# Two-layer trunk of gated FFNs and a pooling, attention and recurrence mixer

A Trainium2 kernel in Tile, and a series of changes to it. Each change is traced through the code, then its result is given.

The kernel keeps a transposed activation `x` in eight SBUF tiles and runs FFN, mixer and FFN for each of two layers as a list of `units`. Each unit's weight block is loaded by DMA into a "raw" tile, split by ScalarE and VectorE into a float32r high part and low part, and multiplied on TensorE with three matmuls per product into a PSUM bank. Tiles come from tagged pools: 72 slots of tag "s", 3 of "raw", 2 of "pad" and 8 PSUM banks. Inside the mixer, the recurrence, pooling, score and attention-value work is cut into steps that `side.run` issues between units, paced by modelled engine clocks or forced when a later unit needs the result. Tile adds the semaphores; under `manual_schedule` the code's own issue order decides which tile asks for a slot when.

## The inputs

The reference program's inputs, by name, type and shape:

~~~text
x: float32 [1, 512, 1024]
ffn1_norm: float32 [2, 1024]
ffn1_w_in: float32 [2, 1024, 5632]
ffn1_w_out: float32 [2, 2816, 1024]
mix_norm: float32 [2, 1024]
w_in: float32 [2, 1024, 5376]
pool_w: float32 [2, 4, 64, 64]
pool_scale: float32 [2, 256]
attn_lambda: float32 [2, 4, 64]
attn_subln: float32 [2, 128]
lru_conv_w: float32 [2, 4, 256]
lru_conv_b: float32 [2, 256]
lru_w_a: float32 [2, 2, 4, 64, 64]
lru_b_a: float32 [2, 2, 256]
lru_w_x: float32 [2, 2, 4, 64, 64]
lru_b_x: float32 [2, 2, 256]
lru_lambda: float32 [2, 2, 256]
w_branch_pool: float32 [2, 256, 1024]
w_branch_attn: float32 [2, 512, 1024]
w_branch_lru: float32 [2, 256, 1024]
merge_bias: float32 [2, 3, 1024]
w_out: float32 [2, 1024, 1024]
ffn2_norm: float32 [2, 1024]
ffn2_w_in: float32 [2, 1024, 5632]
ffn2_w_out: float32 [2, 2816, 1024]
final_norm: float32 [1024]
~~~

## The kernel

This version passes the check below.

~~~python
import math
from contextlib import ExitStack
import concourse.bass as bass
import concourse.tile as tile
from concourse import mybir
from concourse._compat import with_exitstack
F32 = mybir.dt.float32
F32R = mybir.dt.float32r
AF = mybir.ActivationFunctionType
ALU = mybir.AluOpType
ADD, SUB, MUL, MAX, MIN = ALU.add, ALU.subtract, ALU.mult, ALU.max, ALU.min
PSUM = bass.MemoryType.PSUM
DEPTH = 2
D = 1024
S = 512
KD = D // 128
DFF = 2816
KF = DFF // 128
NH = 4
EPS = 1e-6
SUB_EPS = 1e-5
WINDOWS = (2, 4, 8, 16)
LAM_INIT = [0.8 - 0.6 * math.exp(-0.3 * l) for l in range(DEPTH)]
SLOPES = [2.0 ** (-2.0 * (h + 1)) for h in range(NH)]
OFF_P, OFF_Q, OFF_K, OFF_V, OFF_LX, OFF_LG, OFF_G = 0, 256, 768, 1280, 1792, 2048, 2304
PCOLS = {}
NP = 0
for _name, _n in [
    ("g1", 8), ("gm", 8), ("g2", 8), ("mb", 24), ("ba", 4), ("bx", 4), ("lam", 4), ("ps", 2),
    ("sub", 1), ("cw", 8), ("cb", 2), ("lp", 4),
]:
    PCOLS[_name] = (NP, _n)
    NP += _n
NPAR = DEPTH * NP + 8
C_ID, C_ONE, C_DIST, C_EDGE, C_INVW, C_EPS = 0, 128, 256, 256 + 896, 256 + 896 + 32, 256 + 896 + 34
NCST = C_EPS + 2
SLOTS = 72
LOOK = 2
AHEAD = 2.0
class Block:
    def __init__(self, load):
        self.load = load
        self.raw = None
class Counted:
    def __init__(self, eng, fixed, rate):
        self.eng, self.fixed, self.rate, self.t = eng, fixed, rate, 0.0
    def __getattr__(self, name):
        fn = getattr(self.eng, name)
        def call(*args, **kw):
            o = kw["out"] if "out" in kw else args[0]
            n = 1
            for d in o.shape[1:]:
                n *= d
            rate = self.rate
            if name in ("tensor_copy", "tensor_scalar"):
                rate *= 0.5
            if name == "matmul" and kw["rhs"].dtype == F32:
                rate *= 4.0
            self.t += self.fixed + n * rate
            return fn(*args, **kw)
        return call
class Unit:
    def __init__(self, block, view, mm, after, nk=8, cost=5.2, shape=None):
        self.block = block
        self.view = view
        self.mm = mm
        self.after = after
        self.nk = nk
        self.cost = cost
        self.shape = shape or [8, 128]
        self.hi = self.lo = None
        self.late = 0
@with_exitstack
def trunk_kernel(ctx, tc, xT, pm, cst, bd, f1i, f1o, win, wbp, wba, wbl, wout, f2i, f2o, out):
    nc = tc.nc
    V, A, PE, SP = Counted(nc.vector, 0.075, 0.00104), Counted(nc.scalar, 0.14, 0.00083), Counted(nc.tensor, 0.0, 0.00042), nc.sync
    cp_ = ctx.enter_context(tc.tile_pool(name="const", bufs=1))
    sp = ctx.enter_context(tc.tile_pool(name="slots", bufs=SLOTS))
    rp = ctx.enter_context(tc.tile_pool(name="raw", bufs=3))
    wp = ctx.enter_context(tc.tile_pool(name="whl", bufs=3))
    dp = ctx.enter_context(tc.tile_pool(name="pad", bufs=2))
    mp = ctx.enter_context(tc.tile_pool(name="small", bufs=24))
    pp = ctx.enter_context(tc.tile_pool(name="psum", bufs=8, space=PSUM))
    def slot(dt=F32, name="s"):
        return sp.tile([128, S], dt, tag="s", name=name)
    def bank(name="ps"):
        return pp.tile([128, S], F32, tag="ps", name=name)
    def small(n=1):
        return mp.tile([128, 4], F32, tag="m", name="m")[:, 0:n]
    def f(t):
        return t.bitcast(F32)
    def hilo(src, name):
        hi, lo = slot(F32R, name + "h"), slot(F32R, name + "l")
        A.activation(out=hi, in_=src, func=AF.Copy)
        V.tensor_tensor(out=lo, in0=src, in1=f(hi), op=SUB)
        return hi, lo
    def mm3(acc, wh, wl, zh, zl, first, last):
        PE.matmul(acc, lhsT=wh, rhs=zh, start=first, stop=False)
        PE.matmul(acc, lhsT=wh, rhs=zl, start=False, stop=False)
        PE.matmul(acc, lhsT=wl, rhs=zh, start=False, stop=last)
    par = cp_.tile([128, NPAR], F32, tag="par", name="par")
    cs = cp_.tile([128, NCST], F32, tag="cst", name="cst")
    hmb = cp_.tile([128, DEPTH * 24], F32, tag="hmb", name="hmb")
    hab = cp_.tile([128, DEPTH * 8], F32, tag="hab", name="hab")
    sp4 = cp_.tile([128, DEPTH * 4], F32, tag="sp4", name="sp4")
    nlam = cp_.tile([128, DEPTH], F32, tag="nlam", name="nlam")
    subg = cp_.tile([128, DEPTH], F32, tag="subg", name="subg")
    ident = cs[:, C_ID:C_ID + 128]
    ones = cs[:, C_ONE:C_ONE + 128]
    def pc(l, name, i):
        o = l * NP + PCOLS[name][0] + i
        return par[:, o:o + 1]
    def pcs(l, name):
        o = l * NP + PCOLS[name][0]
        return par[:, o:o + PCOLS[name][1]]
    x = [None] * KD
    st = {}
    def z_chunk(m, gain):
        zh, zl = slot(F32R, "zh"), slot(F32R, "zl")
        A.activation(out=zh, in_=x[m], func=AF.Copy, scale=gain(m))
        V.scalar_tensor_tensor(out=zl, in0=x[m], scalar=gain(m), in1=f(zh), op0=MUL, op1=SUB)
        st["z"][m] = (zh, zl)
        sq_chunk(m)
    def sq_chunk(m):
        if m == 0:
            st["acc"] = slot(name="acc")
            A.activation(out=st["acc"], in_=x[m], func=AF.Square)
        else:
            q = slot(name="sq")
            A.activation(out=q, in_=x[m], func=AF.Square)
            V.tensor_tensor(out=st["acc"], in0=st["acc"], in1=q, op=ADD)
    def rsqrt_newton(y0, m):
        t, r = slot(name="nt"), slot(name="r")
        V.tensor_tensor(out=t, in0=y0, in1=y0, op=MUL)
        V.scalar_tensor_tensor(out=t, in0=t, scalar=-0.5, in1=m, op0=MUL, op1=MUL)
        V.scalar_tensor_tensor(out=r, in0=t, scalar=1.5, in1=y0, op0=ADD, op1=MUL)
        return r
    def inv_rms(acc, n, eps, col):
        ps = bank("nrm")
        PE.matmul(ps, lhsT=ones, rhs=acc, start=True, stop=True)
        y0, m = slot(name="y0"), slot(name="m")
        A.activation(out=y0, in_=ps, func=AF.Abs_reciprocal_sqrt, scale=1.0 / n, bias=cs[:, C_EPS + col:C_EPS + col + 1])
        V.tensor_scalar(out=m, in0=ps, scalar1=1.0 / n, scalar2=eps, op0=MUL, op1=ADD)
        return rsqrt_newton(y0, m)
    def norm_R():
        st["R"] = inv_rms(st.pop("acc"), D, EPS, 0)
    units = []
    hooks = {}
    def add_hook(i, fn):
        hooks.setdefault(i, []).append(fn)
    def blk(pieces):
        def load(raw):
            for dst, src in pieces:
                SP.dma_start(out=dst(raw), in_=src)
        return Block(load)
    def cols_block(w, c0, n=256):
        return blk([(
            lambda raw: raw[:, 0:8 * n].rearrange("p (k f) -> p k f", f=n),
            w[:, c0:c0 + n].rearrange("(k p) f -> p k f", p=128),
        )])
    def col_view(s, n=256, k=8, c=128):
        return lambda raw: raw[:, 0:k * n].rearrange("p (k f) -> p k f", f=n)[:, :, s * c:(s + 1) * c]
    def zmm(get_bank, nk=KD, src="z"):
        def mm(u, k0, k1):
            if k0 == 0:
                get_bank(True)
            acc = get_bank(False)
            for k in range(k0, k1):
                zh, zl = st[src][k]
                mm3(acc, u.hi[:, k * 128:(k + 1) * 128], u.lo[:, k * 128:(k + 1) * 128], zh, zl, k == 0, k == nk - 1)
        return mm
    def new_bank_fn(box):
        def g(make):
            if make:
                box["ps"] = bank()
            return box["ps"]
        return g
    def ffn(l, wi, wo, next_gain, last):
        h = [None] * KF
        def pair(j, bg, bu, s):
            box, bx2 = {}, {}
            def after_gate():
                g, th = slot(name="g"), slot(name="th")
                V.tensor_tensor(out=g, in0=box["ps"], in1=st["R"], op=MUL)
                A.activation(out=th, in_=g, func=AF.Tanh, scale=0.5)
                V.scalar_tensor_tensor(out=g, in0=th, scalar=1.0, in1=g, op0=ADD, op1=MUL)
                V.tensor_tensor(out=g, in0=g, in1=st["R"], op=MUL)
                box["g"] = g
            def after_up():
                g = box["g"]
                V.tensor_tensor(out=g, in0=bx2["ps"], in1=g, op=MUL)
                h[j] = hilo(g, "h")
            units.append(Unit(bg, col_view(s), zmm(new_bank_fn(box)), after_gate))
            units.append(Unit(bu, col_view(s), zmm(new_bank_fn(bx2)), after_up))
        for jj in range(KF // 2):
            bg, bu = cols_block(wi, jj * 256), cols_block(wi, DFF + jj * 256)
            pair(2 * jj, bg, bu, 0)
            pair(2 * jj + 1, bg, bu, 1)
        kbs = [(0, 8), (8, 15), (15, KF)]
        for cg in range(4):
            blocks = []
            for k0, k1 in kbs:
                blocks.append(blk([(
                    lambda raw, n=k1 - k0: raw[:, 0:n * 256].rearrange("p (k f) -> p k f", f=256),
                    wo[k0 * 128:k1 * 128, cg * 256:(cg + 1) * 256].rearrange("(k p) f -> p k f", p=128),
                )]))
            boxes = [{}, {}]
            order = [(b, s) for b in range(3) for s in range(2)] if cg < 3 else [(b, s) for s in range(2) for b in range(3)]
            for b, s in order:
                k0, k1 = kbs[b]
                def mm(u, a0, a1, k0=k0, k1=k1, box=boxes[s]):
                    if k0 == 0:
                        box["ps"] = bank()
                    for k in range(k0, k1):
                        o = (k - k0) * 128
                        mm3(box["ps"], u.hi[:, o:o + 128], u.lo[:, o:o + 128], h[k][0], h[k][1], k == 0, k == KF - 1)
                def after(m=2 * cg + s, box=boxes[s], fin=b == 2):
                    if not fin:
                        return
                    if m == 0:
                        st["z"] = [None] * KD
                    V.scalar_tensor_tensor(out=x[m], in0=box["ps"], scalar=0.25, in1=x[m], op0=MUL, op1=ADD)
                    if last:
                        sq_chunk(m)
                    else:
                        z_chunk(m, next_gain)
                n = k1 - k0
                units.append(Unit(blocks[b], col_view(s, 256, n), mm, after, nk=n, cost=0.65 * n, shape=[n, 128]))
    def mixer(l, side):
        g = {}
        proj = lambda off, n=256: cols_block(win[l], off, n)
        def tile128(block, s, after):
            box = {}
            units.append(Unit(block, col_view(s), zmm(new_bank_fn(box)), lambda: after(box["ps"])))
        lx, xf = [None] * 2, [None] * 2
        lru = {}
        def after_lx(c):
            def fn(ps):
                lx[c] = slot(name="lx")
                V.tensor_tensor(out=lx[c], in0=ps, in1=st["R"], op=MUL)
                if c == 1:
                    side.add("lru", lru_steps())
            return fn
        def conv(c):
            t = slot(name="xf")
            A.activation(out=t, in_=lx[c], func=AF.Identity, scale=pc(l, "cw", 2 * 2 + c), bias=pc(l, "cb", c))
            for j, (o0, o1, i0) in ((0, (2, S, 0)), (1, (1, S, 0)), (3, (0, S - 1, 1))):
                V.scalar_tensor_tensor(
                    out=t[:, o0:o1], in0=lx[c][:, i0:i0 + o1 - o0], scalar=pc(l, "cw", 2 * j + c), in1=t[:, o0:o1], op0=MUL, op1=ADD)
            xf[c] = t
            lx[c] = None
        def lru_gate(d, c):
            e = d * 2 + c
            r, i = bank("r"), bank("i")
            PE.matmul(r, lhsT=g["bd"][:, e * 128:(e + 1) * 128], rhs=xf[c], start=True, stop=True)
            PE.matmul(i, lhsT=g["bd"][:, (4 + e) * 128:(5 + e) * 128], rhs=xf[c], start=True, stop=True)
            th, a, t, ix = slot(name="thr"), slot(name="a"), slot(name="tl"), slot(name="ix")
            A.activation(out=th, in_=r, func=AF.Tanh, scale=0.5, bias=hab[:, l * 8 + e:l * 8 + e + 1])
            A.activation(out=ix, in_=i, func=AF.Tanh, scale=0.5, bias=hab[:, l * 8 + 4 + e:l * 8 + 5 + e])
            sc = sp4[:, l * 4 + e:l * 4 + e + 1]
            A.activation(out=a, in_=th, func=AF.Exp, scale=sc, bias=sc)
            A.activation(out=t, in_=th, func=AF.Tanh, scale=sc, bias=sc)
            A.activation(out=th, in_=a, func=AF.Square)
            V.scalar_tensor_tensor(out=ix, in0=ix, scalar=1.0, in1=xf[c], op0=ADD, op1=MUL)
            V.scalar_tensor_tensor(out=t, in0=th, scalar=1.0, in1=t, op0=ADD, op1=MUL)
            V.tensor_scalar(out=t, in0=t, scalar1=-1.0, scalar2=1e-26, op0=MUL, op1=MAX)
            lru[d, c] = (a, t, ix)
        def lru_root():
            for key in [k for k in lru if k[0] != "h"]:
                a, m, ix = lru[key]
                y0 = slot(name="y0")
                A.activation(out=y0, in_=m, func=AF.Abs_reciprocal_sqrt)
                lru[key] = (a, m, ix, y0)
        def lru_scan(d, c):
            a, m, ix, y0 = lru.pop((d, c))
            V.tensor_tensor(out=m, in0=m, in1=y0, op=MUL)
            V.tensor_tensor(out=y0, in0=m, in1=y0, op=MUL)
            V.tensor_scalar(out=y0, in0=y0, scalar1=-0.25, scalar2=0.75, op0=MUL, op1=ADD)
            V.tensor_tensor(out=m, in0=m, in1=y0, op=MUL)
            V.tensor_tensor(out=m, in0=m, in1=ix, op=MUL)
            hh = slot(name="hs")
            if d == 0:
                V.tensor_tensor_scan(out=hh, data0=a, data1=m, initial=0.0, op0=MUL, op1=ADD)
            else:
                V.tensor_tensor_scan(out=hh[:, ::-1], data0=a[:, ::-1], data1=m[:, ::-1], initial=0.0, op0=MUL, op1=ADD)
            lru["h", d, c] = hh
        def lru_out(c):
            hs = lru.pop(("h", 0, c))
            V.tensor_tensor(out=hs, in0=hs, in1=lru.pop(("h", 1, c)), op=ADD)
            V.scalar_tensor_tensor(out=hs, in0=hs, scalar=0.5, in1=g.pop(("gelu", c)), op0=MUL, op1=MUL)
            g["lru", c] = hilo(hs, "lr")
        def lru_steps():
            yield 2.2, lambda: conv(0)
            yield 2.2, lambda: conv(1)
            for c in range(2):
                for d in range(2):
                    yield 1.8, lambda d=d, c=c: lru_gate(d, c)
                yield 0.1, lru_root
                for d in range(2):
                    yield 3.6, lambda d=d, c=c: lru_scan(d, c)
            while ("gelu", 1) not in g:
                yield None, None
            for c in range(2):
                yield 2.0, lambda c=c: lru_out(c)
        def after_lg(c):
            def fn(ps):
                t, q = slot(name="lg"), slot(name="lq")
                V.tensor_tensor(out=t, in0=ps, in1=st["R"], op=MUL)
                A.activation(out=q, in_=t, func=AF.Square)
                k = math.sqrt(2.0 / math.pi)
                V.tensor_scalar(out=q, in0=q, scalar1=0.044715 * k, scalar2=k, op0=MUL, op1=ADD)
                V.tensor_tensor(out=q, in0=q, in1=t, op=MUL)
                A.activation(out=q, in_=q, func=AF.Tanh)
                V.scalar_tensor_tensor(out=t, in0=q, scalar=1.0, in1=t, op0=ADD, op1=MUL)
                g["gelu", c] = t
            return fn
        pads = {}
        def after_p(c):
            def fn(ps):
                P = dp.tile([128, 544], F32, tag="pad", name="pad")
                V.memset(P[:, 0:16], 0.0)
                V.memset(P[:, 528:544], 0.0)
                V.tensor_tensor(out=P[:, 16:528], in0=ps, in1=st["R"], op=MUL)
                pads[c] = P
                if c == 0:
                    side.add("pool", pool_steps())
            return fn
        def pool_win(c):
            P = pads.pop(c)
            W, o = dp.tile([128, 544], F32, tag="pad", name="padw"), slot(name="pw")
            tt = lambda out_, i0, i1: V.tensor_tensor(out=out_, in0=i0, in1=i1, op=ADD)
            if c == 0:
                tt(o[0:64], P[0:64, 15:527], P[0:64, 16:528])
                tt(W[64:128, 0:543], P[64:128, 0:543], P[64:128, 1:544])
                tt(o[64:128], W[64:128, 14:526], W[64:128, 16:528])
            else:
                tt(W[:, 0:543], P[:, 0:543], P[:, 1:544])
                tt(W[:, 0:541], W[:, 0:541], W[:, 2:543])
                tt(o[0:64], W[0:64, 12:524], W[0:64, 16:528])
                tt(W[64:128, 0:537], W[64:128, 0:537], W[64:128, 4:541])
                tt(o[64:128], W[64:128, 8:520], W[64:128, 16:528])
            e0 = C_EDGE + c * 16
            for t0, k in ((0, 0), (S - 8, 8)):
                V.tensor_tensor(out=o[:, t0:t0 + 8], in0=o[:, t0:t0 + 8], in1=cs[:, e0 + k:e0 + k + 8], op=MUL)
            V.scalar_tensor_tensor(out=o, in0=o, scalar=cs[:, C_INVW + c:C_INVW + c + 1], in1=P[:, 16:528], op0=MUL, op1=SUB)
            g["pw", c] = o
        def pool_mm(c):
            ps = bank("pool")
            PE.matmul(ps, lhsT=g["bd"][:, (8 + c) * 128:(9 + c) * 128], rhs=g.pop(("pw", c)), start=True, stop=True)
            hi, lo = slot(F32R, "ph"), slot(F32R, "pl")
            A.activation(out=hi, in_=ps, func=AF.Copy, scale=pc(l, "ps", c))
            V.scalar_tensor_tensor(out=lo, in0=ps, scalar=pc(l, "ps", c), in1=f(hi), op0=MUL, op1=SUB)
            g["pool", c] = (hi, lo)
        def pool_steps():
            for c in range(2):
                while c not in pads:
                    yield None, None
                yield 3.5, lambda c=c: pool_win(c)
            for c in range(2):
                yield 0.7, lambda c=c: pool_mm(c)
        vt, qk = [None] * 4, {}
        def v_rows(box):
            ps = bank("rt")
            for t in range(4):
                PE.transpose(ps[:, t * 128:(t + 1) * 128], st["R"][:, t * 128:(t + 1) * 128], ident)
            rc = small(4)
            V.tensor_copy(out=rc, in_=ps.rearrange("p (t c) -> p t c", c=128)[:, :, 0:1].rearrange("p t c -> p (t c)"))
            box["rc"] = rc
        def v_units():
            box = {}
            for q in range(2):
                b = blk([(
                    lambda raw: raw.rearrange("p (k f) -> p k f", f=512),
                    win[l][q * 512:(q + 1) * 512, OFF_V:OFF_V + 512].rearrange("(k p) f -> p k f", p=128),
                )])
                for s in range(2):
                    def mm(u, a0, a1, kk=q * 4 + s * 2):
                        if kk == 0:
                            box["ps"] = [bank("v") for _ in range(4)]
                        for t in range(4):
                            for k in (kk, kk + 1):
                                zh, zl = st["z"][k]
                                o = (k - kk) * 512
                                wh, wl = u.hi[:, o:o + 512], u.lo[:, o:o + 512]
                                th, tl = zh[:, t * 128:(t + 1) * 128], zl[:, t * 128:(t + 1) * 128]
                                acc = box["ps"][t]
                                PE.matmul(acc, lhsT=th, rhs=wh, start=k == 0, stop=False)
                                PE.matmul(acc, lhsT=th, rhs=wl, start=False, stop=False)
                                PE.matmul(acc, lhsT=tl, rhs=wh, start=False, stop=k == KD - 1)
                    def after(q=q, s=s):
                        if (q, s) == (0, 0):
                            v_rows(box)
                        if (q, s) != (1, 1):
                            return
                        for t in range(4):
                            hi, lo = slot(F32R, "vh"), slot(F32R, "vl")
                            rc = box["rc"][:, t:t + 1]
                            A.activation(out=hi, in_=box["ps"][t], func=AF.Copy, scale=rc)
                            V.scalar_tensor_tensor(out=lo, in0=box["ps"][t], scalar=rc, in1=f(hi), op0=MUL, op1=SUB)
                            vt[t] = (hi, lo)
                    units.append(Unit(
                        b, lambda raw, s=s: raw.rearrange("p (k f) -> p k f", f=512)[:, 2 * s:2 * s + 2, :],
                        mm, after, shape=[2, 512]))
        def after_q(h):
            def fn(ps):
                t = slot(name="q")
                V.scalar_tensor_tensor(out=t, in0=ps, scalar=-0.125 / SLOPES[h], in1=st["R"], op0=MUL, op1=MUL)
                qa = [slot(F32R, "qa0"), slot(F32R, "qa1")]
                for m in range(2):
                    a, b = slice(64 * m, 64 * m + 64), slice(64 - 64 * m, 128 - 64 * m)
                    A.activation(out=qa[m][a], in_=t[a], func=AF.Copy)
                    V.tensor_tensor(out=qa[m][b], in0=t[a], in1=f(qa[m])[a], op=SUB)
                qk["q", h] = qa
            return fn
        def after_k(h):
            def fn(ps):
                t = slot(name="k")
                V.tensor_tensor(out=t, in0=ps, in1=st["R"], op=MUL)
                kh = [slot(F32R, "kh0"), slot(F32R, "kh1")]
                kl = slot(F32R, "kl")
                for m in range(2):
                    a, b = slice(64 * m, 64 * m + 64), slice(64 - 64 * m, 128 - 64 * m)
                    A.activation(out=kh[m][a], in_=t[a], func=AF.Copy)
                    V.tensor_tensor(out=kl[a], in0=t[a], in1=f(kh[m])[a], op=SUB)
                    A.activation(out=kh[m][b], in_=t[a], func=AF.Copy)
                qk["k", h] = (kh, kl)
                if h == 0:
                    side.add("sc", score_steps())
                    side.add("av", av_steps())
            return fn
        wts = {}
        progress = {"t": -1}
        def score(h, qb):
            qa, (kh, kl) = qk["q", h], qk["k", h]
            ss = small(4)
            e = []
            for m in range(2):
                r = slice(64 * m, 64 * m + 64)
                ps = bank("sc")
                qs = slice(qb * 128, qb * 128 + 128)
                PE.matmul(ps, lhsT=qa[m][:, qs], rhs=kh[m], start=True, stop=False)
                PE.matmul(ps, lhsT=qa[m][r, qs], rhs=kl[r], start=False, stop=True)
                t = slot(name="e")
                c0 = C_DIST + 384 - 128 * qb
                V.tensor_tensor_reduce(
                    out=t, in0=ps, in1=cs[:, c0:c0 + S], op0=ADD, op1=MIN, scale=SLOPES[h], scalar=3.0e38, accum_out=ss[:, m:m + 1])
                A.activation(out=t, in_=t, func=AF.Exp, scale=-1.0, bias=ss[:, m:m + 1], accum_out=ss[:, 2 + m:3 + m])
                e.append(t)
            rs = small(2)
            V.reciprocal(rs, ss[:, 2:4])
            V.tensor_tensor(out=rs[:, 1:2], in0=rs[:, 1:2], in1=nlam[:, l:l + 1], op=MUL)
            A.activation(out=e[0], in_=e[0], func=AF.Copy, scale=rs[:, 0:1])
            V.scalar_tensor_tensor(out=e[0], in0=e[1], scalar=rs[:, 1:2], in1=e[0], op0=MUL, op1=ADD)
            wts[h, qb] = e[0]
            if qb == 3:
                del qk["q", h], qk["k", h]
        def score_steps():
            for h in range(NH):
                for qb in range(4):
                    while ("q", h) not in qk or ("k", h) not in qk or (h > 0 and qb >= 2 and progress["t"] < h - 1):
                        yield None, None
                    yield 2.3, lambda h=h, qb=qb: score(h, qb)
        wT, av = {}, {}
        def transp(h, kb):
            ps = bank("wT")
            for qb in range(4):
                PE.transpose(ps[:, qb * 128:(qb + 1) * 128], wts[h, qb][:, kb * 128:(kb + 1) * 128], ident)
            hi, lo = slot(F32R, "wh"), slot(F32R, "wl")
            A.activation(out=hi, in_=ps, func=AF.Copy)
            V.tensor_tensor(out=lo, in0=ps, in1=f(hi), op=SUB)
            wT[h, kb] = (hi, lo)
            if kb == 3:
                for qb in range(4):
                    del wts[h, qb]
                progress["t"] = h
        def avmm(h, kb):
            if kb == 0:
                av[h] = bank("av")
            vh, vl = vt[kb]
            wh, wl = wT.pop((h, kb))
            es = slice(h * 128, h * 128 + 128)
            mm3(av[h], vh[:, es], vl[:, es], wh, wl, kb == 0, kb == 3)
        def subln_sq(h):
            o, q = slot(name="o"), slot(name="oq")
            V.tensor_copy(out=o, in_=av.pop(h))
            A.activation(out=q, in_=o, func=AF.Square)
            g["o", h] = (o, q)
        def subln(h):
            o, q = g.pop(("o", h))
            r = inv_rms(q, 128, SUB_EPS, 1)
            V.scalar_tensor_tensor(out=o, in0=o, scalar=subg[:, l:l + 1], in1=r, op0=MUL, op1=MUL)
            g["attn", h] = hilo(o, "at")
        def av_steps():
            for h in range(NH):
                while (h, 3) not in wts:
                    yield None, None
                yield 1.2, lambda h=h: (transp(h, 0), transp(h, 1))
                yield 1.2, lambda h=h: (transp(h, 2), transp(h, 3), avmm(h, 0), avmm(h, 1))
                yield 0.6, lambda h=h: (avmm(h, 2), avmm(h, 3), subln_sq(h))
                yield 3.6, lambda h=h: subln(h)
        def after_gate(b, c):
            def fn(ps):
                t = slot(name="gt")
                V.tensor_tensor(out=t, in0=ps, in1=st["R"], op=MUL)
                o = l * 24 + b * 8 + c
                A.activation(out=t, in_=t, func=AF.Tanh, scale=0.5, bias=hmb[:, o:o + 1])
                g["gate", b, c] = t
            return fn
        def gates(b, cpair):
            block = proj(OFF_G + b * D + cpair * 256)
            for s in range(2):
                tile128(block, s, after_gate(b, cpair * 2 + s))
        def y02(cpair):
            cs0 = slice(cpair * 256, cpair * 256 + 256)
            b = blk([
                (lambda raw: raw[:, 0:512].rearrange("p (k f) -> p k f", f=256), wbp[l][:, cs0].rearrange("(k p) f -> p k f", p=128)),
                (lambda raw: raw[:, 512:1024].rearrange("p (k f) -> p k f", f=256), wbl[l][:, cs0].rearrange("(k p) f -> p k f", p=128)),
            ])
            box = {}
            def mm(u, a0, a1):
                while not all((n, c) in g for n in ("pool", "lru") for c in range(2)):
                    assert side.run(True)
                for s in range(2):
                    for bi, n in enumerate(("pool", "lru")):
                        ps = box[s, bi] = bank("y")
                        for k in range(2):
                            o = (bi * 2 + k) * 256 + s * 128
                            mm3(ps, u.hi[:, o:o + 128], u.lo[:, o:o + 128], *g[n, k], k == 0, k == 1)
                if cpair == 3:
                    for n in ("pool", "lru"):
                        for c in range(2):
                            del g[n, c]
            def after():
                for s in range(2):
                    c = cpair * 2 + s
                    t0, t2 = g.pop(("gate", 0, c)), g.pop(("gate", 2, c))
                    V.scalar_tensor_tensor(out=t0, in0=t0, scalar=1.0, in1=box[s, 0], op0=ADD, op1=MUL)
                    V.scalar_tensor_tensor(out=t2, in0=t2, scalar=1.0, in1=box[s, 1], op0=ADD, op1=MUL)
                    V.tensor_tensor(out=t0, in0=t0, in1=t2, op=ADD)
                    g["part", c] = t0
            units.append(Unit(b, lambda raw: raw[:, 0:1024].rearrange("p (k f) -> p k f", f=256), mm, after, shape=[4, 256]))
        def y1(cpair):
            b = blk([(
                lambda raw: raw[:, 0:1024].rearrange("p (k f) -> p k f", f=256),
                wba[l][:, cpair * 256:cpair * 256 + 256].rearrange("(k p) f -> p k f", p=128),
            )])
            box = {}
            def mm(u, a0, a1):
                while not all(("attn", h) in g for h in range(NH)):
                    assert side.run(True)
                for s in range(2):
                    ps = box[s] = bank("y1")
                    for k in range(4):
                        o = k * 256 + s * 128
                        mm3(ps, u.hi[:, o:o + 128], u.lo[:, o:o + 128], *g["attn", k], k == 0, k == 3)
                if cpair == 3:
                    for k in range(4):
                        del g["attn", k]
            def after():
                if cpair == 0:
                    st["mg"] = [None] * KD
                for s in range(2):
                    c = cpair * 2 + s
                    t, p = g.pop(("gate", 1, c)), g.pop(("part", c))
                    V.scalar_tensor_tensor(out=t, in0=t, scalar=1.0, in1=box[s], op0=ADD, op1=MUL)
                    V.tensor_tensor(out=t, in0=t, in1=p, op=ADD)
                    st["mg"][c] = hilo(t, "mg")
            units.append(Unit(b, lambda raw: raw[:, 0:1024].rearrange("p (k f) -> p k f", f=256), mm, after, shape=[4, 256]))
        def load_bd():
            g["bd"] = cp_.tile([128, 1280], F32, tag="bd", name="bd")
            SP.dma_start(out=g["bd"], in_=bd[l])
        n0 = len(units)
        b = proj(OFF_LX)
        for c in range(2):
            tile128(b, c, after_lx(c))
        add_hook(n0, load_bd)
        v_units()
        def qkheads(h0):
            bq, bk = proj(OFF_Q + h0 * 128), proj(OFF_K + h0 * 128)
            for s in range(2):
                tile128(bq, s, after_q(h0 + s))
            for s in range(2):
                tile128(bk, s, after_k(h0 + s))
        qkheads(0)
        b = proj(OFF_P)
        for c in range(2):
            tile128(b, c, after_p(c))
        b = proj(OFF_LG)
        for c in range(2):
            tile128(b, c, after_lg(c))
        gates(0, 0)
        gates(2, 0)
        gates(1, 0)
        gates(0, 1)
        gates(2, 1)
        qkheads(2)
        y02(0)
        gates(1, 1)
        gates(0, 2)
        gates(2, 2)
        y02(1)
        gates(1, 2)
        gates(0, 3)
        gates(2, 3)
        y02(2)
        gates(1, 3)
        y02(3)
        for cpair in range(4):
            y1(cpair)
        for cg in range(4):
            b = cols_block(wout[l], cg * 256)
            for s in range(2):
                box = {}
                def after(m=2 * cg + s, box=box):
                    if m == 0:
                        st["z"] = [None] * KD
                    V.scalar_tensor_tensor(out=x[m], in0=box["ps"], scalar=0.5, in1=x[m], op0=MUL, op1=ADD)
                    z_chunk(m, lambda mm_: pc(l, "g2", mm_))
                units.append(Unit(b, col_view(s), zmm(new_bank_fn(box), src="mg"), after))
    class Side:
        def __init__(self):
            self.threads = []
        def add(self, name, gen):
            self.threads.append([name, gen, None])
        def run(self, force=False):
            did = False
            low = PE.t - 6.0
            V.t, A.t = max(V.t, low), max(A.t, low)
            for t in list(self.threads):
                if t[2] is None:
                    t[2] = next(t[1], "end")
                    if t[2] == "end":
                        self.threads.remove(t)
                        continue
                    if t[2][1] is None:
                        t[2] = None
                        continue
                cost, fn = t[2]
                if not force and max(V.t, A.t) + cost > PE.t + AHEAD:
                    continue
                fn()
                did = True
                t[2] = None
            return did
    side = Side()
    def prologue():
        SP.dma_start(out=par, in_=pm)
        for m in range(KD):
            x[m] = slot(name="x")
        for m in range(2):
            SP.dma_start(out=x[m], in_=xT[m * 128:(m + 1) * 128, :])
    def prologue2():
        for m in range(2, KD):
            SP.dma_start(out=x[m], in_=xT[m * 128:(m + 1) * 128, :])
        SP.dma_start(out=cs, in_=cst)
    def prologue3():
        st["z"] = [None] * KD
        for m in range(KD):
            z_chunk(m, lambda mm_: pc(0, "g1", mm_))
    def derived():
        for l in range(DEPTH):
            V.tensor_scalar(out=hmb[:, l * 24:l * 24 + 24], in0=pcs(l, "mb"), scalar1=0.5, scalar2=None, op0=MUL)
            V.tensor_scalar(out=hab[:, l * 8:l * 8 + 4], in0=pcs(l, "ba"), scalar1=0.5, scalar2=None, op0=MUL)
            V.tensor_scalar(out=hab[:, l * 8 + 4:l * 8 + 8], in0=pcs(l, "bx"), scalar1=0.5, scalar2=None, op0=MUL)
            V.tensor_scalar(out=subg[:, l:l + 1], in0=pcs(l, "sub"), scalar1=1.0 - LAM_INIT[l], scalar2=None, op0=MUL)
            lam = pcs(l, "lam")
            w, q, s, p = small(4), small(4), small(4), small(4)
            A.activation(out=w, in_=lam, func=AF.Abs)
            A.activation(out=w, in_=w, func=AF.Exp, scale=-1.0)
            V.tensor_scalar(out=q, in0=w, scalar1=2.0, scalar2=None, op0=ADD)
            V.reciprocal(q, q)
            V.tensor_tensor(out=s, in0=w, in1=q, op=MUL)
            V.tensor_tensor(out=q, in0=s, in1=s, op=MUL)
            V.memset(p, 1.0 / 19.0)
            for n in (17, 15, 13, 11, 9, 7, 5, 3, 1):
                V.tensor_tensor(out=p, in0=p, in1=q, op=MUL)
                V.tensor_scalar(out=p, in0=p, scalar1=1.0 / n, scalar2=None, op0=ADD)
            V.tensor_tensor(out=p, in0=p, in1=s, op=MUL)
            V.tensor_scalar(out=w, in0=lam, scalar1=-1.0, scalar2=0.0, op0=MUL, op1=MAX)
            V.scalar_tensor_tensor(out=w, in0=p, scalar=2.0, in1=w, op0=MUL, op1=ADD)
            V.tensor_scalar(out=sp4[:, l * 4:l * 4 + 4], in0=w, scalar1=-4.0, scalar2=None, op0=MUL)
            lp = pcs(l, "lp")
            pr = small(2)
            V.tensor_tensor(out=pr[:, 0:1], in0=lp[:, 0:1], in1=lp[:, 1:2], op=MUL)
            V.tensor_tensor(out=pr[:, 1:2], in0=lp[:, 2:3], in1=lp[:, 3:4], op=MUL)
            ps = bank("lam")
            PE.matmul(ps[:, 0:2], lhsT=ones, rhs=pr, start=True, stop=True)
            e = small(2)
            A.activation(out=e, in_=ps[:, 0:2], func=AF.Exp)
            V.tensor_tensor(out=nlam[:, l:l + 1], in0=e[:, 1:2], in1=e[:, 0:1], op=SUB)
            V.tensor_scalar(out=nlam[:, l:l + 1], in0=nlam[:, l:l + 1], scalar1=-LAM_INIT[l], scalar2=None, op0=ADD)
    starts = {}
    def phase(fn, late):
        n = len(units)
        fn()
        for u in units[n:n + 2]:
            u.late = late
        starts[n] = late
    for l in range(DEPTH):
        phase(lambda: ffn(l, f1i[l], f1o[l], lambda m, l=l: pc(l, "gm", m), False), 1)
        n = len(units)
        mixer(l, side)
        for u in units[n:n + 2]:
            u.late = 1
        starts[n] = 1
        nw = len(units) - 8
        for u in units[nw:nw + 2]:
            u.late = 2
        last = l == DEPTH - 1
        phase(lambda: ffn(l, f2i[l], f2o[l], None if last else (lambda m, l=l: pc(l + 1, "g1", m)), last), 1)
    blocks = []
    for u in units:
        if not blocks or all(b is not u.block for b in blocks[-4:]):
            blocks.append(u.block)
    last_use = {}
    for i, u in enumerate(units):
        last_use[id(u.block)] = i
    state = {"dma": 0, "split": 0, "held": 0}
    def loads():
        while state["dma"] < len(blocks) and state["held"] < 3:
            b = blocks[state["dma"]]
            b.raw = rp.tile([128, 2048], F32, tag="raw", name="raw")
            b.load(b.raw)
            state["dma"] += 1
            state["held"] += 1
    def split(i):
        u = units[i]
        a, c = u.shape
        n = a * c
        u.hi = wp.tile([128, 1024], F32R, tag="wh", name="wh")
        u.lo = wp.tile([128, 1024], F32R, tag="wl", name="wl")
        src = u.view(u.block.raw)
        hi = u.hi[:, 0:n].rearrange("p (k f) -> p k f", f=c)
        lo = u.lo[:, 0:n].rearrange("p (k f) -> p k f", f=c)
        A.activation(out=hi, in_=src, func=AF.Copy)
        V.tensor_tensor(out=lo, in0=src, in1=f(hi), op=SUB)
        if last_use[id(u.block)] == i:
            u.block.raw = None
            state["held"] -= 1
            loads()
    def splits_to(i):
        while state["split"] < len(units) and state["split"] <= i:
            split(state["split"])
            state["split"] += 1
    def finish(i):
        u = units[i]
        u.after()
        u.hi = u.lo = None
        for fn in hooks.get(i, []):
            fn()
    with tc.manual_schedule():
        prologue()
        loads()
        prologue2()
        prologue3()
        i = 0
        while i < len(units):
            u = units[i]
            if u.late:
                w = units[i + 1]
                splits_to(i + 2)
                u.mm(u, 0, u.nk - u.late)
                if i in starts:
                    norm_R()
                w.mm(w, 0, w.nk - w.late)
                u.mm(u, u.nk - u.late, u.nk)
                w.mm(w, w.nk - w.late, w.nk)
                splits_to(i + 3)
                finish(i)
                finish(i + 1)
                i += 2
                if i == 2:
                    derived()
            else:
                splits_to(i + LOOK)
                u.mm(u, 0, u.nk)
                finish(i)
                side.run()
                i += 1
        r = inv_rms(st.pop("acc"), D, EPS, 0)
        for m in range(KD):
            o = DEPTH * NP + m
            V.scalar_tensor_tensor(out=x[m], in0=x[m], scalar=par[:, o:o + 1], in1=r, op0=MUL, op1=MUL)
            SP.dma_start(out=out[m * 128:(m + 1) * 128, :], in_=x[m])
_OUTS = [((1024, 512), "float32")]
def _constants():
    import numpy as np
    c = np.zeros((128, NCST), np.float32)
    c[:, C_ID:C_ID + 128] = np.eye(128, dtype=np.float32)
    c[:, C_ONE:C_ONE + 128] = 1.0
    c[:, C_DIST:C_DIST + 896] = np.abs(np.arange(128)[:, None] - (np.arange(896)[None, :] - 384))
    t = np.arange(S)
    for gr, w in enumerate(WINDOWS):
        count = np.minimum(t + w - w // 2, S) - np.maximum(t - w // 2, 0)
        ratio = w / count
        rows = slice((gr % 2) * 64, (gr % 2) * 64 + 64)
        e = C_EDGE + (gr // 2) * 16
        c[rows, e:e + 8] = ratio[:8]
        c[rows, e + 8:e + 16] = ratio[S - 8:]
        c[rows, C_INVW + gr // 2] = 1.0 / w
    c[:, C_EPS] = EPS
    c[:, C_EPS + 1] = SUB_EPS
    return c
def _columns(a):
    import numpy as np
    return np.ascontiguousarray(np.asarray(a).reshape(-1, 128).T)
def kernel(**inputs):
    import numpy as np
    import concourse.bacc as _bacc
    import concourse.tile as _tile
    from concourse import mybir as _mybir
    from concourse.bass_utils import run_bass_kernel_spmd as _run
    i = {k: np.asarray(v) for k, v in inputs.items()}
    xT = np.ascontiguousarray(i["x"][0].T)
    pm = np.zeros((128, NPAR), np.float32)
    bd = np.zeros((DEPTH, 128, 10, 128), np.float32)
    for l in range(DEPTH):
        cols = {
            "g1": _columns(i["ffn1_norm"][l]), "gm": _columns(i["mix_norm"][l]), "g2": _columns(i["ffn2_norm"][l]),
            "mb": _columns(i["merge_bias"][l]), "ba": _columns(i["lru_b_a"][l]), "bx": _columns(i["lru_b_x"][l]),
            "lam": _columns(i["lru_lambda"][l]), "ps": _columns(i["pool_scale"][l]), "sub": _columns(i["attn_subln"][l]),
            "cw": _columns(i["lru_conv_w"][l]), "cb": _columns(i["lru_conv_b"][l]),
        }
        for name, a in cols.items():
            o = l * NP + PCOLS[name][0]
            pm[:, o:o + a.shape[1]] = a
        o = l * NP + PCOLS["lp"][0]
        pm[0:64, o:o + 4] = i["attn_lambda"][l].T
        for s in range(2):
            r = slice(64 * s, 64 * s + 64)
            for c in range(2):
                for d in range(2):
                    bd[l, r, d * 2 + c, r] = i["lru_w_a"][l, d, 2 * c + s]
                    bd[l, r, 4 + d * 2 + c, r] = i["lru_w_x"][l, d, 2 * c + s]
                bd[l, r, 8 + c, r] = i["pool_w"][l, 2 * c + s]
    pm[:, DEPTH * NP:] = _columns(i["final_norm"])
    given = {
        "xT": xT, "pm": pm, "cst": _constants(), "bd": bd.reshape(DEPTH, 128, 1280),
        "f1i": i["ffn1_w_in"], "f1o": i["ffn1_w_out"], "win": i["w_in"], "wbp": i["w_branch_pool"],
        "wba": i["w_branch_attn"], "wbl": i["w_branch_lru"], "wout": i["w_out"],
        "f2i": i["ffn2_w_in"], "f2o": i["ffn2_w_out"],
    }
    nc = _bacc.Bacc("TRN2", target_bir_lowering=False, num_devices=1)
    arrays, args = {}, []
    for name, a in given.items():
        a = np.ascontiguousarray(a)
        arrays[f"in_{name}_dram"] = a
        args.append(nc.dram_tensor(f"in_{name}_dram", a.shape, _mybir.dt.from_np(a.dtype), kind="ExternalInput").ap())
    for n, (shape, dtype) in enumerate(_OUTS):
        dt = _mybir.dt.from_np(np.dtype(dtype))
        args.append(nc.dram_tensor(f"out_{n}_dram", shape, dt, kind="ExternalOutput").ap())
    with _tile.TileContext(nc) as tc:
        trunk_kernel(tc, *args)
    r = _run(nc, [arrays], core_ids=[0])
    got = r.results[0]["out_0_dram"]
    return np.ascontiguousarray(got.T).reshape(1, 512, 1024)
~~~

## The check

Each version is built for the chip and then run in the instruction-level simulator with its race detector on. The run must end, and the outputs must be finite and agree with the reference within bounds. A version can fail by a data race (a PSUM bank conflict among them), a semaphore race, a deadlock, NaN or inf, wrong values, a read of memory that it has not written, or a refusal by the build. The simulator fills memory that was never written with NaN and refuses most reads of bytes that still belong to an earlier tile. Tile gives a tile its slot at its first write; tiles of one tag take their slots in the order in which the code first writes them, while other ready work may be reordered; a deadlock over slots is found when the kernel is built.

## Change 1, to the kernel above

~~~diff
--- before.py
+++ after.py
@@ -36,29 +36,10 @@
 NCST = C_EPS + 2
 SLOTS = 72
 LOOK = 2
-AHEAD = 2.0
 class Block:
     def __init__(self, load):
         self.load = load
         self.raw = None
-class Counted:
-    def __init__(self, eng, fixed, rate):
-        self.eng, self.fixed, self.rate, self.t = eng, fixed, rate, 0.0
-    def __getattr__(self, name):
-        fn = getattr(self.eng, name)
-        def call(*args, **kw):
-            o = kw["out"] if "out" in kw else args[0]
-            n = 1
-            for d in o.shape[1:]:
-                n *= d
-            rate = self.rate
-            if name in ("tensor_copy", "tensor_scalar"):
-                rate *= 0.5
-            if name == "matmul" and kw["rhs"].dtype == F32:
-                rate *= 4.0
-            self.t += self.fixed + n * rate
-            return fn(*args, **kw)
-        return call
 class Unit:
     def __init__(self, block, view, mm, after, nk=8, cost=5.2, shape=None):
         self.block = block
@@ -73,7 +54,7 @@
 @with_exitstack
 def trunk_kernel(ctx, tc, xT, pm, cst, bd, f1i, f1o, win, wbp, wba, wbl, wout, f2i, f2o, out):
     nc = tc.nc
-    V, A, PE, SP = Counted(nc.vector, 0.075, 0.00104), Counted(nc.scalar, 0.14, 0.00083), Counted(nc.tensor, 0.0, 0.00042), nc.sync
+    V, A, PE, SP = nc.vector, nc.scalar, nc.tensor, nc.sync
     cp_ = ctx.enter_context(tc.tile_pool(name="const", bufs=1))
     sp = ctx.enter_context(tc.tile_pool(name="slots", bufs=SLOTS))
     rp = ctx.enter_context(tc.tile_pool(name="raw", bufs=3))
@@ -263,11 +244,10 @@
             A.activation(out=th, in_=a, func=AF.Square)
             V.scalar_tensor_tensor(out=ix, in0=ix, scalar=1.0, in1=xf[c], op0=ADD, op1=MUL)
             V.scalar_tensor_tensor(out=t, in0=th, scalar=1.0, in1=t, op0=ADD, op1=MUL)
-            V.tensor_scalar(out=t, in0=t, scalar1=-1.0, scalar2=1e-26, op0=MUL, op1=MAX)
+            V.tensor_scalar(out=t, in0=t, scalar1=-1.0, scalar2=1e-30, op0=MUL, op1=MAX)
             lru[d, c] = (a, t, ix)
         def lru_root():
-            for key in [k for k in lru if k[0] != "h"]:
-                a, m, ix = lru[key]
+            for key, (a, m, ix) in lru.items():
                 y0 = slot(name="y0")
                 A.activation(out=y0, in_=m, func=AF.Abs_reciprocal_sqrt)
                 lru[key] = (a, m, ix, y0)
@@ -295,7 +275,8 @@
             for c in range(2):
                 for d in range(2):
                     yield 1.8, lambda d=d, c=c: lru_gate(d, c)
-                yield 0.1, lru_root
+            yield 0.1, lru_root
+            for c in range(2):
                 for d in range(2):
                     yield 3.6, lambda d=d, c=c: lru_scan(d, c)
             while ("gelu", 1) not in g:
@@ -519,7 +500,7 @@
             box = {}
             def mm(u, a0, a1):
                 while not all((n, c) in g for n in ("pool", "lru") for c in range(2)):
-                    assert side.run(True)
+                    assert side.run(100.0)
                 for s in range(2):
                     for bi, n in enumerate(("pool", "lru")):
                         ps = box[s, bi] = bank("y")
@@ -547,7 +528,7 @@
             box = {}
             def mm(u, a0, a1):
                 while not all(("attn", h) in g for h in range(NH)):
-                    assert side.run(True)
+                    assert side.run(100.0)
                 for s in range(2):
                     ps = box[s] = bank("y1")
                     for k in range(4):
@@ -620,12 +601,11 @@
     class Side:
         def __init__(self):
             self.threads = []
+            self.clock = 0.0
         def add(self, name, gen):
             self.threads.append([name, gen, None])
-        def run(self, force=False):
+        def run(self, budget):
             did = False
-            low = PE.t - 6.0
-            V.t, A.t = max(V.t, low), max(A.t, low)
             for t in list(self.threads):
                 if t[2] is None:
                     t[2] = next(t[1], "end")
@@ -636,10 +616,11 @@
                         t[2] = None
                         continue
                 cost, fn = t[2]
-                if not force and max(V.t, A.t) + cost > PE.t + AHEAD:
+                if cost > budget:
                     continue
                 fn()
                 did = True
+                budget -= cost
                 t[2] = None
             return did
     side = Side()
@@ -748,6 +729,7 @@
         u.hi = u.lo = None
         for fn in hooks.get(i, []):
             fn()
+        side.clock += u.cost
     with tc.manual_schedule():
         prologue()
         loads()
@@ -775,7 +757,7 @@
                 splits_to(i + LOOK)
                 u.mm(u, 0, u.nk)
                 finish(i)
-                side.run()
+                side.run(3.2)
                 i += 1
         r = inv_rms(st.pop("acc"), D, EPS, 0)
         for m in range(KD):
~~~

The change removes `Counted`, paces `side.run` by a fixed budget of 3.2 per unit or 100.0 when forced, issues one `lru_root` after all gates, and lowers the floor to 1e-30. Two things are to be checked: whether tiles of tag "s" held at once fit `SLOTS` when steps costing over 3.2 wait for forced runs, and whether `lru.items()` yields only three-tuples in `lru_root`.

`lru_scan` costs 3.6, `pool_win` 3.5 and `subln` 3.6, against `side.run(3.2)`. Their threads stop there until `side.run(100.0)` in `y02(0)`, which comes after `qkheads(2)`. Steps of 2.3, 1.2 and 0.6 fit, so heads 0 and 1 are scored and head 0 reaches `subln_sq(0)`.

Entering `after_k(2)`, tag "s" holds `x` 8, `z` 16, `R` 1, v 8, four `lru` entries of `a`, `t`, `ix`, `y0` 16, gelu 2, head 1's `wts` 4, `o` and `q` 2, gates 10, `qa` 4: 71. Its own `t` is the 72nd, so `kh[0]` is the 73rd. Every holder is still to be read by work issued after that write: the scans, `lru_out`, `score`, `transp`, `avmm`, `subln(0)`, later units, this `after_k`'s own copies. `kh[0]` waits for them, they stand behind `kh[0]`, and the build finds the circle.

`lru.items()` sees four three-tuples, and reassigning existing keys is harmless. A second fault waits: both "pad" slots hold `P` tiles when `pool_win(0)` asks for `W`. That step is first issued inside `y02(0)`, so `after_k(2)` stops first.

Verdict: it deadlocks.

Result: the version deadlocked.

~~~text
DeadlockException: Deadlock detected!
Tile kh0_3799 (needed by I-3802, InstActivation from kernel.py::404) is waiting for a slot of tag 's' of pool 'slots' (bufs=72); all of that tag's slots are held by a_2747, a_2809, a_2862, a_2917, e_3199, e_3256, e_3415, e_3477, gt_3299, gt_3351, gt_3408, gt_3470, gt_3520, gt_3554, gt_3586, gt_3621, gt_3653, gt_3687, ix_2749, ix_2811, ix_2864, ix_2919, k_3797, lg_3187, lg_3244, o_3435, oq_3436, qa0_3721, qa0_3760, qa1_3722, qa1_3761, r_2591, tl_2748, tl_2810, tl_2863, tl_2918, vh_2788, vh_2792, vh_2796, vh_2800, vl_2789, vl_2793, vl_2797, vl_2801, x_86, x_87, x_88, x_89, x_90, x_91, x_92, x_93 [cut]
[cut]
~~~

## Change 2, to the kernel above

~~~diff
--- before.py
+++ after.py
@@ -593,9 +593,9 @@
         gates(1, 0)
         gates(0, 1)
         gates(2, 1)
-        qkheads(2)
         y02(0)
         gates(1, 1)
+        qkheads(2)
         gates(0, 2)
         gates(2, 2)
         y02(1)
@@ -620,13 +620,15 @@
     class Side:
         def __init__(self):
             self.threads = []
-        def add(self, name, gen):
-            self.threads.append([name, gen, None])
+            self.gap = 0
+        def add(self, name, gen, wait=1):
+            self.threads.append([name, gen, None, self.gap + wait])
         def run(self, force=False):
             did = False
-            low = PE.t - 6.0
-            V.t, A.t = max(V.t, low), max(A.t, low)
+            self.gap += 1
             for t in list(self.threads):
+                if t[3] >= self.gap and not force:
+                    continue
                 if t[2] is None:
                     t[2] = next(t[1], "end")
                     if t[2] == "end":
~~~

The change moves `qkheads(2)` after `y02(0)` and `gates(1, 1)`, drops the lower clamp on `V.t` and `A.t`, and delays new `Side` threads by a `gap` count. Two things are to be checked: whether the forced loop in `y02(0)` always progresses while heads 2 and 3 are unprojected, and whether tiles of tag "s" held at once fit `SLOTS` under the new pacing.

`lru_steps` waits only for `("gelu", 1)` and `pool_steps` only for `pads`, both produced by units ahead of `y02(0)`; neither touches `qk`. The loop in `y02(0)` needs no projection of heads 2 and 3. Without the clamp, each FFN gate/up pair adds 10.3 to `PE.t`, 5.3 to `V.t` and 3.1 to `A.t`, so every step is admitted. After `after_p(1)` and that run's `lru_gate(1, 1)` and `score(0, 2)`, tag "s" holds 43 for `x`, `z`, `R`, v, q and k, 8 for `lru` and 3 `wts`: 54 of 72. Both places hold so far.

`after_p(0)` adds the pool thread with `self.gap + wait`, one above the current `gap`. The run after that unit raises `gap` by one, so `t[3] >= self.gap` is true and the thread is skipped. `after_p(1)` then fills the second of two "pad" slots.

Only now does `pool_win(0)` ask for `W`, a third "pad" tile. The first `P` is last read at the end of `pool_win(0)`, the second in `pool_win(1)`, both issued after `W` on VectorE. `W` needs a slot that only those reads release: a deadlock.

Verdict: it deadlocks.

Result: the version deadlocked.

~~~text
DeadlockException: Deadlock detected!
Tile raw_3249 (needed by I-3250, InstDMACopy from kernel.py::154) is waiting for a slot of tag 'raw' (without tag= or offset=, a tile's tag is its name) of pool 'raw' (bufs=3); all of that tag's slots are held by raw_2861, raw_2951, raw_3085.
Tile padw_3150 (needed by I-3153, InstTensorTensor from kernel.py::60) is waiting for a slot of tag 'pad' of pool 'pad' (bufs=2); all of that tag's slots are held by pad_3043, pad_3112.
If the tiles on a line above must be live at the same time, raise bufs= for their tag or give some of them another tag.
  line 854, in kernel: with _tile.TileContext(nc) as tc:
~~~

## Change 3, to the kernel above

~~~diff
--- before.py
+++ after.py
@@ -266,6 +266,7 @@
             V.tensor_scalar(out=t, in0=t, scalar1=-1.0, scalar2=1e-26, op0=MUL, op1=MAX)
             lru[d, c] = (a, t, ix)
         def lru_root():
+            A.t += 2.6
             for key in [k for k in lru if k[0] != "h"]:
                 a, m, ix = lru[key]
                 y0 = slot(name="y0")
@@ -322,7 +323,8 @@
                 V.memset(P[:, 528:544], 0.0)
                 V.tensor_tensor(out=P[:, 16:528], in0=ps, in1=st["R"], op=MUL)
                 pads[c] = P
-                if c == 0:
+                pool_win(c)
+                if c == 1:
                     side.add("pool", pool_steps())
             return fn
         def pool_win(c):
@@ -352,10 +354,6 @@
             V.scalar_tensor_tensor(out=lo, in0=ps, scalar=pc(l, "ps", c), in1=f(hi), op0=MUL, op1=SUB)
             g["pool", c] = (hi, lo)
         def pool_steps():
-            for c in range(2):
-                while c not in pads:
-                    yield None, None
-                yield 3.5, lambda c=c: pool_win(c)
             for c in range(2):
                 yield 0.7, lambda c=c: pool_mm(c)
         vt, qk = [None] * 4, {}
@@ -620,13 +618,15 @@
     class Side:
         def __init__(self):
             self.threads = []
-        def add(self, name, gen):
-            self.threads.append([name, gen, None])
+            self.gap = 0
+        def add(self, name, gen, wait=1):
+            self.threads.append([name, gen, None, self.gap + wait])
         def run(self, force=False):
             did = False
-            low = PE.t - 6.0
-            V.t, A.t = max(V.t, low), max(A.t, low)
+            self.gap += 1
             for t in list(self.threads):
+                if t[3] >= self.gap and not force:
+                    continue
                 if t[2] is None:
                     t[2] = next(t[1], "end")
                     if t[2] == "end":
~~~

The change calls `pool_win` directly in `after_p`, adds 2.6 to `A.t` in `lru_root`, drops the lower clamp on `V.t` and `A.t`, and delays new `Side` threads by a `gap` count. Two things are to be checked: whether each "pad" tile's slot can be freed before the third and fourth are written, and whether tiles of tag "s" held at once fit `SLOTS` under the new pacing.

`after_p(0)` writes `P` and at once calls `pool_win(0)`, which writes `W` and ends with the `scalar_tensor_tensor` that reads `P` last. All these accesses are on VectorE, and `after_p(1)` is issued behind them. The "pad" order is `P`, `W`, `P`, `W`, two live at a time, so the third and fourth tiles wait only for reads already issued.

Without the clamp, 22 FFN gate/up pairs each add 10.3 to `PE.t` but 5.3 to `V.t` and 3.1 to `A.t`; the 2.6 in `lru_root` cannot close that, so every step is admitted, one per thread per run, starting one run late. `lru_out(1)` and `pool_mm(1)` are issued before `y02(0)`.

The fullest point is `transp(2, 2)`, after `gates(1, 1)`: `x` 8, `z` 16, `R` 1, v 8, pool and lru pairs 8, two attention pairs 4, gates 8, `part` 2, head 3's q and k 5, `wts` 5, `wT` 4 and the new pair 2, making 71 of 72. The transposes of `transp(2, 3)` read head 2's `wts` last, freeing four slots before its own pair. Head 3 also peaks at 71.

Verdict: it passes the check.

Result: the version passed the check.

## Change 4, to the kernel above

~~~diff
--- before.py
+++ after.py
@@ -73,7 +73,7 @@
 @with_exitstack
 def trunk_kernel(ctx, tc, xT, pm, cst, bd, f1i, f1o, win, wbp, wba, wbl, wout, f2i, f2o, out):
     nc = tc.nc
-    V, A, PE, SP = Counted(nc.vector, 0.075, 0.00104), Counted(nc.scalar, 0.14, 0.00083), Counted(nc.tensor, 0.0, 0.00042), nc.sync
+    V, A, PE, SP = nc.vector, nc.scalar, nc.tensor, nc.sync
     cp_ = ctx.enter_context(tc.tile_pool(name="const", bufs=1))
     sp = ctx.enter_context(tc.tile_pool(name="slots", bufs=SLOTS))
     rp = ctx.enter_context(tc.tile_pool(name="raw", bufs=3))
@@ -263,11 +263,10 @@
             A.activation(out=th, in_=a, func=AF.Square)
             V.scalar_tensor_tensor(out=ix, in0=ix, scalar=1.0, in1=xf[c], op0=ADD, op1=MUL)
             V.scalar_tensor_tensor(out=t, in0=th, scalar=1.0, in1=t, op0=ADD, op1=MUL)
-            V.tensor_scalar(out=t, in0=t, scalar1=-1.0, scalar2=1e-26, op0=MUL, op1=MAX)
+            V.tensor_scalar(out=t, in0=t, scalar1=-1.0, scalar2=1e-30, op0=MUL, op1=MAX)
             lru[d, c] = (a, t, ix)
         def lru_root():
-            for key in [k for k in lru if k[0] != "h"]:
-                a, m, ix = lru[key]
+            for key, (a, m, ix) in lru.items():
                 y0 = slot(name="y0")
                 A.activation(out=y0, in_=m, func=AF.Abs_reciprocal_sqrt)
                 lru[key] = (a, m, ix, y0)
@@ -295,7 +294,8 @@
             for c in range(2):
                 for d in range(2):
                     yield 1.8, lambda d=d, c=c: lru_gate(d, c)
-                yield 0.1, lru_root
+            yield 0.1, lru_root
+            for c in range(2):
                 for d in range(2):
                     yield 3.6, lambda d=d, c=c: lru_scan(d, c)
             while ("gelu", 1) not in g:
@@ -519,7 +519,7 @@
             box = {}
             def mm(u, a0, a1):
                 while not all((n, c) in g for n in ("pool", "lru") for c in range(2)):
-                    assert side.run(True)
+                    assert side.run(100.0)
                 for s in range(2):
                     for bi, n in enumerate(("pool", "lru")):
                         ps = box[s, bi] = bank("y")
@@ -547,7 +547,7 @@
             box = {}
             def mm(u, a0, a1):
                 while not all(("attn", h) in g for h in range(NH)):
-                    assert side.run(True)
+                    assert side.run(100.0)
                 for s in range(2):
                     ps = box[s] = bank("y1")
                     for k in range(4):
@@ -620,12 +620,11 @@
     class Side:
         def __init__(self):
             self.threads = []
+            self.clock = 0.0
         def add(self, name, gen):
             self.threads.append([name, gen, None])
-        def run(self, force=False):
+        def run(self, budget):
             did = False
-            low = PE.t - 6.0
-            V.t, A.t = max(V.t, low), max(A.t, low)
             for t in list(self.threads):
                 if t[2] is None:
                     t[2] = next(t[1], "end")
@@ -636,10 +635,11 @@
                         t[2] = None
                         continue
                 cost, fn = t[2]
-                if not force and max(V.t, A.t) + cost > PE.t + AHEAD:
+                if cost > budget:
                     continue
                 fn()
                 did = True
+                budget -= cost
                 t[2] = None
             return did
     side = Side()
@@ -748,6 +748,7 @@
         u.hi = u.lo = None
         for fn in hooks.get(i, []):
             fn()
+        side.clock += u.cost
     with tc.manual_schedule():
         prologue()
         loads()
@@ -775,7 +776,7 @@
                 splits_to(i + LOOK)
                 u.mm(u, 0, u.nk)
                 finish(i)
-                side.run()
+                side.run(3.2)
                 i += 1
         r = inv_rms(st.pop("acc"), D, EPS, 0)
         for m in range(KD):
~~~

The change leaves `Counted` unused, gives `side.run` a budget of 3.2 per unit or 100.0 when forced, runs `lru_root` once after all gates, and sets the floor to 1e-30. Two things are to be checked: whether every `lru` value is a three-tuple while `lru_root` iterates and reassigns, and whether live tiles of tag "s" fit `SLOTS` with `lru_scan`, `pool_win` and `subln` costing above 3.2.

`lru_gate` stores `(a, t, ix)` under four keys. The single `lru_root` runs before any `lru_scan`, so no "h" key exists, and `lru[key] = (a, m, ix, y0)` replaces the value of a key already visited without resizing the dictionary. That place holds.

A run of 3.2 never admits `lru_scan` at 3.6, `pool_win` at 3.5 or `subln` at 3.6. They wait for `side.run(100.0)` in `y02(0)`, behind `qkheads(2)`. Scores of heads 0 and 1 are issued meanwhile, and head 0 stops after `subln_sq(0)`. Before `after_k(2)` the "s" tiles are `x` 8, `z` 16, `R` 1, v 8, `lru` 16, gelu 2, head 1's `wts` 4, `o` and `q` 2, five `gates` calls 10, `qa` of two heads 4: 71. Its `t` makes 72.

`kh[0]`, written by `A.activation(out=kh[m][a], in_=t[a], func=AF.Copy)`, finds no slot. All 72 tiles have readers issued after it, so none is released: deadlock. `pool_win(0)` would also lack a third "pad" slot, but it is issued only in `y02(0)`, later.

Verdict: it deadlocks.

Result: the version deadlocked.

~~~text
DeadlockException: Deadlock detected!
Tile kh0_3799 (needed by I-3802, InstActivation from kernel.py::423) is waiting for a slot of tag 's' of pool 'slots' (bufs=72); all of that tag's slots are held by a_2747, a_2809, a_2862, a_2917, e_3199, e_3256, e_3415, e_3477, gt_3299, gt_3351, gt_3408, gt_3470, gt_3520, gt_3554, gt_3586, gt_3621, gt_3653, gt_3687, ix_2749, ix_2811, ix_2864, ix_2919, k_3797, lg_3187, lg_3244, o_3435, oq_3436, qa0_3721, qa0_3760, qa1_3722, qa1_3761, r_2591, tl_2748, tl_2810, tl_2863, tl_2918, vh_2788, vh_2792, vh_2796, vh_2800, vl_2789, vl_2793, vl_2797, vl_2801, x_86, x_87, x_88, x_89, x_90, x_91, x_92, x_93 [cut]
[cut]
~~~
